# A change to a kernel

A Trainium2 kernel in raw Bass. Each change is traced through the code before it is run; then its result is given, and at the end why.

## The inputs

From the reference program:

~~~python
D_MODEL = 1024
BATCH = 1
SEQ = 512
DEPTH = 2
N_MIXERS = 2
PLE_DIM = 256
ATT_HEADS = 16
ATT_HEAD_DIM = 64
ATT_WIDTH = ATT_HEADS * ATT_HEAD_DIM
QUERY_BLOCK = 128
REC_HEADS = 8
REC_KEY_DIM = 128
REC_VAL_DIM = 128
REC_WIDTH = REC_HEADS * REC_KEY_DIM
REC_VWIDTH = REC_HEADS * REC_VAL_DIM
CHUNK = 64
N_ATT_LAYERS = (DEPTH + 1) // 2
N_REC_LAYERS = DEPTH // 2
EPS = 1e-6
DEPTH_2 = 1
GRID_W = 64
F32 = jnp.float32
HY_WIDTH = D_MODEL // 4
NA_HEAD_DIM = 64
NA_WIDTH = D_MODEL // 2
NA_HEADS = NA_WIDTH // NA_HEAD_DIM
POOL_WIDTH = D_MODEL // 4
POOL_WINDOWS = (2, 4, 8, 16)
POOL_GROUPS = len(POOL_WINDOWS)
POOL_GROUP_DIM = POOL_WIDTH // POOL_GROUPS
IN_WIDTH = 3 * HY_WIDTH + 3 * NA_WIDTH + POOL_WIDTH
SHORT_CONV = 3
FILTER_EMB = 33
FILTER_BANDS = (FILTER_EMB - 1) // 2
FILTER_HIDDEN = 64
DECAY_FAST = 0.3
DECAY_SLOW = 1.5
DECAY_TARGET = 1e-2
NA_KH_MAX = 8
NA_KW = 16
N_EXPERTS = 16
EC_CAPACITY = 2
EXPERT_FF = 2 * D_MODEL
_drawn_inputs = setup_inputs
def setup_inputs(seed=0):
    out = dict(first_inputs(seed))
    for name, value in second_inputs(seed + 1).items():
        if name != "x":
            out[name + "_2"] = value
    return out
def setup_inputs(seed=0):
    import zlib
    import numpy as np
    out = dict(_drawn_inputs(seed))
    spreads = {}
    factors = {'norm1_g_2': 3.758,
     'hy_short_b_2': 5.734,
     'hy_f_b1_2': 7.269,
     'hy_f_b2_2': 6.978,
     'hy_f_freq_2': 8.0,
     'na_rpb_2': 8.0,
     'mix_norm_g_2': 5.281,
     'norm2_g_2': 6.831,
     'final_g_2': 2.952}
    for name, (base, spread) in spreads.items():
        noise = np.random.default_rng([zlib.crc32(name.encode()), seed]).standard_normal(out[name].shape)
        drawn = base * np.exp(spread * noise) if base else spread * noise
        out[name] = __import__('jax').numpy.asarray(drawn.astype(out[name].dtype))
    for name, factor in factors.items():
        out[name] = (out[name] * factor).astype(out[name].dtype)
    return out
~~~

## The kernel

This version passes the check below. Parts that the changes do not touch are left out, as marked.

~~~python
from contextlib import ExitStack
import numpy as np
import concourse.bass as bass
from concourse import mybir
F32 = mybir.dt.float32
I32 = mybir.dt.int32
ALU = mybir.AluOpType
ACT = mybir.ActivationFunctionType
AX = mybir.AxisListType.X
P = 128
T = 512
TT = T // P
D = 1024
KT = D // P
EPS = 1e-6
AH, AD = 16, 64
RH = 8
# ... lines 18 to 20 left out
RPB_ROWS, RPB_COLS = 15, 31
NE = 16
CAP = 64
FF = 2048
PAIRS = NE // 2
WRING = 8
MOE_BANKS = 4
# ... lines 28 to 32 left out
def constants():
# ... lines 34 to 50 left out
        half = 1 << level
        t = np.arange(P // 2)
        for odd in range(2):
# ... lines 54 to 69 left out
    decay = np.exp(-lin[:, None] * deltas[None, :])
    decay = np.concatenate([decay, decay], axis=1)[token]
# ... lines 72 to 80 left out
        self.jobs, self.banks = jobs, banks
# ... lines 82 to 89 left out
    def bank(self, name):
        return self.banks[self.index[name] % len(self.banks)]
    def nth(self, name):
        return self.index[name] + 1
    def drained(self, name):
        return self.drain_sem[self.reader[name]], self.rank[name]
# ... lines 96 to 119 left out
SPECTRA = [(tag, j, part) for tag in ("H", "Z") for j in range(2) for part in range(2)]
def psum_jobs():
    def rows(name, first, second):
        yield (*name, 0), first
        yield (*name, 1), second
    def pre(n, i):
        yield from rows(("u", n, i), "dve", "dve")
# ... lines 127 to 140 left out
    def tail(layer, middle=()):
        def turned(i):
            yield from rows(("h", layer, i), "act", "dve")
        def ple(i):
# ... lines 145 to 147 left out
        out, gate = list(row_joint("out", layer, 4)), list(row_joint("gate", layer, 2))
# ... lines 149 to 180 left out
        for part in "abcd":
# ... lines 182 to 226 left out
    def out2(i, half):
# ... lines 228 to 238 left out
        for part in range(2):
# ... lines 240 to 243 left out
        for part in range(2):
# ... lines 245 to 264 left out
    for i in range(1, TT):
        yield from out2(i, 0)
        yield from rows(("u", 3, i - 1), "dve", "act")
        yield from out2(i, 1)
        yield ("router", i - 1), "dve"
    yield from rows(("u", 3, TT - 1), "dve", "act")
    yield ("router", TT - 1), "dve"
    yield ("aff",), "dve"
    yield ("slot",), "dve"
LAST = NE - 4
# ... lines 275 to 281 stand in the diff
    if (_kind == "up" and _r < 6 and _r % 2 == 1) or (_kind == "down" and _r < 3):
        FREED_EARLY[_kind, _e, _r] = len(FREED_EARLY) + 1
def moe_jobs():
    def gathered(q):
        for half in range(2):
            yield ("xs", q, half), "dve"
        yield ("affs", q), "dve"
# ... lines 289 to 313 left out
    for half in range(2):
        yield ("y", NE - 1, half), "act"
        yield from added(PAIRS - 1, (half,))
def two_blocks(nc, a, out):
    ctx = ExitStack()
    with ctx:
        def sb(name, cols, dt=F32, rows=P):
            return ctx.enter_context(nc.sbuf_tensor(name, [rows, cols], dt))
        def sem(name):
            return ctx.enter_context(nc.semaphore(name))
        arena = sb("arena", 49152)
        def cut(off, *dims, rows=P):
            n = int(np.prod(dims))
            v = arena[0:rows, off:off + n]
            if len(dims) == 2:
                return v.rearrange("p (a b) -> p a b", a=dims[0])
            if len(dims) == 3:
                return v.rearrange("p (a b c) -> p a b c", a=dims[0], b=dims[1])
            return v
        H = cut(0, TT, D)
        UT0, UT = cut(28672, KT, T), cut(12288, KT, T)
        tri = [0, 128, 384, 768]
        v0 = cut(32768, TT, D)
# ... lines 337 to 358 left out
        i1 = cut(28672, TT, D)
# ... lines 360 to 371 left out
        decay, hs, fh = cut(32768, TT, T), cut(34816, TT, T), cut(47104, TT, T)
# ... lines 373 to 383 left out
        prob2 = [16384, 16384 + 896]
        pt2 = [18176, 18176 + 1024]
# ... lines 386 to 391 stand in the diff
        xs = [cut(40960 + 1024 * n, KT, P) for n in range(2)]
        hT = [cut({NE - 3: 40960, NE - 1: 41984}.get(e, 43008), 16, CAP) for e in range(NE)]
        sil = [cut(44032 + 512 * n, 512) for n in range(2)]
        hrow = cut(45056, 4, 512)
        ohp = cut(47104, TT, P)
        yrow, ohT = cut(47616, D), cut(48640, T)
        rows_out, last_junk = cut(32768, TT, D), cut(44032, 512)
# ... lines 399 to 403 left out
        slot_of = tab[:, P + 2 * T + WIN + CAP:P + 2 * T + WIN + CAP + 1]
        cols = sb("cols", 93)
# ... lines 406 to 408 left out
        gain_mix = cols[:, 32:40]
        hyw = [cols[:, 40 + 6 * n:46 + 6 * n] for n in range(4)]
# ... lines 411 to 417 stand in the diff
        nmx = small[:, 32:40]
        rs = small[:, 40:48]
        rinv = small[:, 48:52]
# ... lines 421 to 432 stand in the diff
        bf = sb("bf", 1)
        fpar = sb("fpar", 3)
        row = sb("row", D)
        poolw = sb("poolw", 2 * P)
        fw = sb("fw", 64 + 64)
        banks = [ctx.enter_context(nc.psum_tensor(f"bank{n}", [P, T], F32)) for n in range(8)]
        filled, by_act, by_dve = sem("filled"), sem("drained_act"), sem("drained_dve")
        led = Ledger(list(psum_jobs()), banks, by_act, by_dve)
        nth, drained = led.nth, led.drained
# ... lines 442 to 445 left out
        y_squared, h_squared = sem("y_squared"), sem("h_squared")
# ... lines 447 to 460 stand in the diff
        joint_loaded = {}
        for s in range(4):
            for n, (tag, c0) in enumerate((("q0", 0), ("k0", D), ("g0", 3 * D))):
                if s < 2:
                    joint_loaded[tag, s] = sem(f"joint_{tag}_{s}")
                for half in range(2):
                    slabs[(tag, s, half)] = (w_cols(wa, c0 + 512 * half + P * s, P), KT, P,
                                             12288 + 6144 * (s % 2) + 2048 * n + 1024 * half,
                                             ("g0", s - 2, "d") if s >= 2 else None, joint_loaded[tag, s % 2])
        half_slabs(("out", 0), a["att_w_out"], (12288, 16384), (("g0", 2, "d"), ("q0", 3, "d")))
        half_slabs(("gate", 0), a["ple_w_gate"][0], (36864, 20480), (("k0", 3, "d"), ("g0s", 7)))
# ... lines 472 to 479 stand in the diff
        rec_slab("g1", 0, 6144, ("i1", 7, 1))
# ... lines 481 to 483 left out
        rec_slab("f1", 3, 6144, ("g1", 1))
        rec_slab("q1", 3, 32768, ("q1", 3))
# ... lines 486 to 494 stand in the diff
            slab(("dft", n), rows_of(a["dft"][n]), TT, T // 2, 8192 + 1024 * n, ("out", 1, 4, 1))
        slab(("hy", 1), w_cols(wi, 512, 256), KT, 256, 16384, ("out", 1, 4, 1))
        slab(("pool", 0), w_cols(wi, 2304, 256), KT, 256, 18432, ("out", 1, 4, 1))
        slab(("q2", 0), w_cols(wi, 768, 256), KT, 256, 24576, ("gate", 1, 7, 1))
        slab(("k2", 0), w_cols(wi, 1280, 256), KT, 256, 26624, ("gate", 1, 7, 1))
        slab(("v2", 0), w_cols(wi, 1792, 512), KT, 512, 20480, ("gate", 1, 7, 1))
        slab(("hy", 0), w_cols(wi, 0, 512), KT, 512, 4096, 2 * TT)
# ... lines 502 to 514 left out
        def row_weights(tag, layer):
            return [cut(slabs[(tag, layer, half)][3], KT, T) for half in range(2)]
# ... lines 517 to 524 stand in the diff
            return [cut(slabs[(tag, j, half)][3], KT, P) for half in range(2)]
        moe_filled, moe_act, moe_dve = sem("moe_filled"), sem("moe_drained_act"), sem("moe_drained_dve")
        moe = Ledger(list(moe_jobs()), banks[4:4 + MOE_BANKS], moe_act, moe_dve)
        ff_filled, sil_ready, h_ready2 = sem("gate_up_filled"), sem("silu_ready"), sem("hidden_ready")
# ... lines 529 to 531 left out
        scratch_written = sem("scratch_written")
        dma_row = sem("row_loaded")
# ... lines 534 to 539 stand in the diff
        router_loaded = sem("router_loaded")
        zc_loaded = sem("zc_loaded")
# ... lines 542 to 572 left out
        def _(sp):
# ... lines 574 to 576 left out
            for name, (src, kt, n, at, after, loaded) in slabs.items():
# ... lines 578 to 581 left out
                if name == ("bias",):
                    sp.wait_ge(scratch_written, 32 * NH)
                    for group in range(16):
                        half, r = divmod(group, 8)
                        rows = bass.AP(a["bias_rows"].tensor, 8 * 32 * RPB_ROWS * half + 32 * r,
# ... lines 587 to 595 left out
            def expert_slab(n):
                kind, e, r = EXPERT_SLABS[n]
# ... lines 598 to 609 left out
            def slab_free(n):
                kind, e, r = EXPERT_SLABS[n]
                if n < LOOSE:
                    sp.wait_ge(w_read, n + 5)
                elif kind == "up" and r < 6:
                    sp.wait_ge(w_read, FREED_EARLY[kind, e, r | 1] + 8)
                elif kind == "up":
                    sp.wait_ge(ff_filled, 4 * e + 4)
                elif r < 3:
                    sp.wait_ge(w_read, FREED_EARLY[kind, e, r] + 8)
                else:
                    sp.wait_ge(moe_filled, moe.nth(("y", e)))
            for n in range(len(EXPERT_SLABS)):
                if n == 0:
                    sp.wait_ge(filled, nth(("k2", NH // 2 - 1)))
                elif n == 1:
                    sp.wait_ge(filled, nth(("conv", 1)))
                elif n == 2:
                    sp.wait_ge(hy_squared, 2)
# ... lines 629 to 634 stand in the diff
                    sp.dma_start(loose[0], gate_row).then_inc(last_loaded[0], 16)
                    for half in range(2):
                        sp.dma_start(loose[1 + half], up_row[:, 1024 * half:1024 * half + 1024]).then_inc(last_loaded[0], 16)
                    sp.wait_ge(filled, nth(("router", TT - 1)))
# ... lines 639 to 642 left out
                if n < WRING - 1:
                    for part in range(2):
                        sp.dma_start(dst[:, :, part, :], src[part]).then_inc(w_loaded[n], 16)
                elif n < WRING + 4:
                    rows = shape[0] // 2
                    for half in range(2):
                        if n >= WRING:
                            sp.wait_ge(w_read, 2 * (n - WRING) + half + 1)
                        sp.dma_start(dst[:, rows * half:rows * half + rows, :], src[:, rows * half:rows * half + rows, :]
                                     ).then_inc(w_loaded[n % WRING], 16)
                elif n >= len(EXPERT_SLABS) - 4:
                    sp.dma_start(dst[:, 0:4, :], src[0]).then_inc(w_loaded[n % WRING], 16)
                    sp.dma_start(dst[:, 4:8, :], src[1]).then_inc(last_loaded[n - len(EXPERT_SLABS) + 4], 16)
# ... lines 656 to 665 left out
        def _(pool):
            roots = [0]
            def tile_root(c):
                roots[0] += 1
                pool.wait_ge(mean_set, roots[0])
                pool.tensor_tensor(tile_rstd[:, c:c + 1], tile_mean[:, c:c + 1], minus_half, ALU.pow).then_inc(root_set, 1)
                pool.wait_ge(root_set, roots[0])
# ... lines 673 to 834 left out
        def _(pe):
# ... lines 836 to 871 left out
            def pre(n, i, src):
                pe.wait_ge(scaled, 4 * n + i + 1)
                tile_transposes(("u", n), i, src)
# ... lines 875 to 1051 left out
                row_product(("i1", 1, 1), tile_1r[:, 0:4, :], wlo[:, 0:4, :])
                row_product(("i1", 2, 0), UT[:, 4:8, 0:P], wlo[:, 4:8, :])
                row_product(("i1", 2, 1), tile_1r[:, 4:8, :], wlo[:, 4:8, :])
# ... lines 1055 to 1059 left out
                row_product(("i1", 4, 1), tile_3r, t4)
# ... lines 1061 to 1311 left out
            pe.wait_ge(*led.freed(("aff",)))
# ... lines 1313 to 1325 left out
            def expert_weights(n, *shape):
                extra = 1 + (n % WRING < 4 and n >= WRING)
                pe.wait_ge(w_loaded[n % WRING], 16 * (n // WRING + 1 + extra))
                return cut(wring[n % WRING], *shape)
            def moe_bank(name):
                if moe.reused(name):
# ... lines 1332 to 1342 stand in the diff
                bank = moe_bank(("affs", q))
                for n in range(2):
# ... lines 1345 to 1352 stand in the diff
                gather_blocks(("xs", q, 0), 0, 4)
                gather_blocks(("xs", q, 1), 4, 4)
                gather_affinities(q)
            def scatter(q, halves=(0, 1)):
                pe.wait_ge(*moe.drained(("y", NE - 1, halves[0]) if q == PAIRS - 1 else ("y", 2 * q + 1)))
                pe.wait_ge(*moe.drained(("where", q)))
                for i in range(TT):
                    for half in halves:
                        bank = moe_bank(("add", q, i, half))
                        pe.matmul(bank[:, :], ohT[:, P * i:P * i + P], yrow[:, 512 * half:512 * half + 512], start=True, stop=True
                                  ).then_inc(moe_filled, 1)
            def where(q):
# ... lines 1365 to 1369 left out
                mm.then_inc(moe_filled, 1)
            def down(e):
# ... lines 1372 to 1384 stand in the diff
            gather_blocks(("xs", 0, 0), 0, 2)
            pe.wait_ge(*moe.drained(("xs", 0, 0)))
            for k in range(KT):
                if k == LOOSE:
                    pe.wait_ge(last_loaded[0], 48)
                else:
                    wgu = expert_weights(SLAB_NUMBER["up", 0, k], 1 + (k < 4), 2, FF // (1 + (k < 4)))
                if k == 2:
                    gather_blocks(("xs", 0, 1), 2, 2)
                    gather_affinities(0)
                    pe.wait_ge(*moe.drained(("xs", 0, 1)))
                if k == 3:
                    gather_blocks(("xs", 0, 2), 4, 4)
                if k == 4:
                    pe.wait_ge(*moe.drained(("xs", 0, 2)))
# ... lines 1400 to 1450 left out
            for half in range(2):
                bank = moe_bank(("y", NE - 1, half))
                for b in range(4):
                    part, late = divmod(b, 2)
                    slab_ = 2 * half + part
                    pe.wait_ge(*moe.drained(("hT", NE - 1, b)))
                    if late:
                        pe.wait_ge(last_loaded[slab_], 64 if slab_ == 0 else 16)
                    else:
                        wd = expert_weights(len(EXPERT_SLABS) - 4 + slab_, 8, 512)
# ... lines 1461 to 1465 left out
                mm.then_inc(moe_filled, 1)
                scatter(PAIRS - 1, (half,))
        @block.scalar
        def _(act):
            junk_free = []
            def y_squares(layer, i):
# ... lines 1472 to 1474 left out
                act.activation(junk, y[layer][:, i, :], ACT.Square, scale=1.0 / 32.0, accum_out=tile_ss[:, 2 * i:2 * i + 1]
                               ).then_inc(y_squared, 1)
                junk_free[:] = [(y_squared, 4 * layer + i + 1)]
# ... lines 1478 to 1483 stand in the diff
                act.activation(dst, H[:, i, :], ACT.Square, scale=1.0 / 32.0,
                               accum_out=tile_ss[:, 8 + i:9 + i]).then_inc(h_squared, 1)
                h_total[0] += 1
                if dst is junk:
                    junk_free[:] = [(h_squared, h_total[0])]
            def copy(dst, name, src=None, scale=1.0, func=ACT.Identity):
                act.wait_ge(filled, nth(name))
                bank = led.bank(name)
                act.activation(dst, bank[:, :] if src is None else src(bank), func, scale=scale).then_inc(by_act, 1)
# ... lines 1493 to 1500 left out
            def joint_gate(j):
                act.wait_ge(*drained(("g0", j, "d")))
                for slot in range(2):
                    ins = act.activation(g0[slot], g0[slot], ACT.Silu)
# ... lines 1505 to 1513 left out
            def tail(layer):
                rows = y[layer]
# ... lines 1516 to 1616 left out
            def head_squares(h):
# ... lines 1618 to 1621 left out
                for i in range(TT):
                    ins = act.activation(osq1[:, i, :], bank[:, P * i:P * i + P], ACT.Square, accum_out=ss[:, i:i + 1])
# ... lines 1624 to 1682 left out
            for m in range(1, NH // 2 + 1):
# ... lines 1684 to 1694 left out
                if m == NH // 2:
                    for n in range(2):
                        act.wait_ge(yh_ready, n + 1)
                        act.activation(mixT2[:, n, :], hy[:, n, 0:T], ACT.Identity, scale=gain_mix[:, n:n + 1]).then_inc(mix_scaled, 1)
                        act.activation(sq_hy[:, n, :], hy[:, n, 0:T], ACT.Square).then_inc(hy_squared, 1)
                act.wait_ge(filled, nth(("o2", m - 1)))
                act.wait_ge(prod_ready, 1)
                act.activation(token_order(sq_na[:, m - 1, :]), strip_major(led.bank(("o2", m - 1))[:, :]), ACT.Square
# ... lines 1703 to 1709 stand in the diff
            def weighted(e):
                if e >= 2 and e % 2 == 0:
                    act.wait_ge(moe_filled, moe.nth(("add", e // 2 - 1, TT - 1, 1)))
                act.wait_ge(moe_filled, moe.nth(("y", e)))
                act.wait_ge(*moe.drained(("affs", e // 2)))
                slots = slice(64 * (e % 2), 64 * (e % 2) + 64)
# ... lines 1716 to 1729 stand in the diff
                    act.wait_ge(moe_filled, moe.nth(("hT", e, b)))
                    bank = moe.bank(("hT", e, b))
# ... lines 1732 to 1738 left out
            act.wait_ge(*moe.drained(("affs", PAIRS - 1)))
            for half in range(2):
                act.wait_ge(moe_filled, moe.nth(("y", NE - 1, half)))
# ... lines 1742 to 1748 stand in the diff
                    if half or i:
                        act.wait_ge(last_squared, TT * half + i)
                    act.activation(last_junk, H[:, i, 512 * half:512 * half + 512], ACT.Square, scale=1.0 / 32.0,
                                   accum_out=tile_ss[:, 2 * i + half:2 * i + half + 1]).then_inc(last_squared, 1)
            act.wait_ge(final_in, 1)
            for i in (2, 3):
                act.wait_ge(rows_gained, TT + i + 1)
                act.activation(rows_out[:, i, :], rows_out[:, i, :], ACT.Identity, scale=tile_rstd[:, i:i + 1]).then_inc(last_scaled, 1)
        @block.vector
        def _(dve):
            steps = [0]
            def step(ins):
                steps[0] += 1
                ins.then_inc(dve_step, 1)
                dve.wait_ge(dve_step, steps[0])
            tile_roots = [0]
            def tile_root(c, first, second):
                tile_roots[0] += 1
                r, m, t = tile_rstd[:, c:c + 1], tile_mean[:, c:c + 1], tile_tmp[:, c:c + 1]
                if second is None:
                    dve.tensor_scalar(m, first, EPS, None, ALU.add).then_inc(mean_set, 1)
                else:
                    dve.tensor_scalar(m, first, second, EPS, ALU.add, ALU.add).then_inc(mean_set, 1)
                dve.wait_ge(mean_set, tile_roots[0])
                dve.wait_ge(root_set, tile_roots[0])
                step(dve.scalar_tensor_tensor(t, r, m, r, ALU.mult, ALU.mult))
                step(dve.tensor_scalar(t, t, -0.5, 1.5, ALU.mult, ALU.add))
                step(dve.tensor_tensor(r, r, t, ALU.mult))
                return r
# ... lines 1778 to 1780 left out
            def pre(n, i, dst):
                r = h_root(n, i)
                dve.tensor_scalar(dst, H[:, i, :], r, None, ALU.mult).then_inc(scaled, 1)
            def transposed(tag, i, half, dst, gain, strips=False):
# ... lines 1785 to 1790 left out
                elif strips:
                    for j in range(4):
                        out_ = dst[:, 4 * half + j, :].rearrange("p (s r c) -> p s r c", s=8, r=8)[:, :, 2 * i:2 * i + 2, :]
                        ins = dve.tensor_scalar(out_, bank[:, j, :].rearrange("p (r s c) -> p s r c", r=2, s=8),
# ... lines 1795 to 1864 left out
                    dve.tensor_tensor(i1[:, t, 0:512], led.bank(("i1", 2, t))[:, :], i1_first[t], ALU.add).then_inc(by_dve, 1)
# ... lines 1866 to 1887 left out
                    return dve.tensor_tensor(dst, led.bank(("i1", p, t))[:, :], more, ALU.add)
# ... lines 1889 to 1903 left out
                    add(i1[:, 2 + t, lo], 7, t, i1[:, 2 + t, lo]).then_inc(by_dve, 1)
            def row_weight(tag, layer, n):
# ... lines 1906 to 1915 stand in the diff
                    elif layer == 0:
                        dve.wait_ge(*drained(("k0", 3, "d")))
                    else:
                        dve.wait_ge(filled, nth(("g1", RH - 1)))
                    ins = dve.tensor_tensor(t2, hi[:, 0:4, :], lo[:, 0:4, :], ALU.add)
                elif n == 1:
                    dve.wait_ge(filled, nth((tag, layer, 1, 1)))
                    dve.wait_ge(*weights_summed(tag, layer, 2))
                    ins = dve.tensor_tensor(lo[:, 0:4, :], hi[:, 4:8, :], t2, ALU.subtract)
                else:
# ... lines 1926 to 1928 left out
                    ins = dve.tensor_tensor(t4 if tag == "gate" else lo[:, 4:8, :], lo[:, 4:8, :], t2, ALU.subtract)
                ins.then_inc(w_summed, 1)
            def input_weight(n):
                lo, hi = [cut(slabs[("i1", half)][3], KT, T) for half in range(2)]
# ... lines 1933 to 1939 stand in the diff
                    dve.wait_ge(*weights_summed("i1", 0, 1))
                    ins = dve.tensor_tensor(t2, hi[:, 4:8, :], t1, ALU.subtract)
                elif n == 4:
                    dve.wait_ge(filled, nth(("gate", 0, 7, 1)))
                    dve.wait_ge(*weights_summed("i1", 0, 2))
                    ins = dve.tensor_tensor(t4, lo[:, 4:8, :], t2, ALU.subtract)
                else:
                    ins = dve.tensor_tensor(hi[:, 0:4, :], hi[:, 4:8, :], hi[:, 0:4, :], ALU.subtract)
                ins.then_inc(w_summed, 1)
            def tail(layer, xT, gain, mix_ready, middle=None, strips=False):
# ... lines 1950 to 1953 left out
                def token_sums(tag, x, ns):
                    a11, a12, a21, a22 = x[:, 0:4, 0:256], x[:, 4:8, 0:256], x[:, 0:4, 256:512], x[:, 4:8, 256:512]
                    for n in ns:
                        if n == 1:
                            ins = dve.tensor_tensor(row_s1, a21, a22, ALU.add)
                        elif n == 3:
                            dve.wait_ge(*rows_added(tag, layer, 1))
                            ins = dve.tensor_tensor(a21, a11, a21, ALU.subtract)
                        elif n == 2:
                            dve.wait_ge(*rows_added(tag, layer, 3))
                            dve.wait_ge(filled, nth((tag, layer, 1, 1)))
                            ins = dve.tensor_tensor(a11, row_s1, a11, ALU.subtract)
                        else:
                            dve.wait_ge(*rows_added(tag, layer, 2))
                            dve.wait_ge(filled, nth((tag, layer, 2, 1)))
                            ins = dve.tensor_tensor(a12, a12, a11, ALU.subtract)
# ... lines 1970 to 2020 left out
                def ple(i):
# ... lines 2022 to 2026 left out
                        dve.tensor_tensor(g[:, c], led.bank(("ple", layer, i, half))[:, :], g[:, c], ALU.mult).then_inc(by_dve, 1)
# ... lines 2028 to 2030 left out
                def rows(i):
# ... lines 2032 to 2148 left out
            for m in range(KT + 1):
                if m >= 1:
                    for n in range(2):
                        h = 2 * m - 2 + n
                        row_inverses(h, None)
                        for i in range(TT):
                            pr = cut(prob0[n] + tri[i], P * (i + 1))
                            ins = dve.tensor_scalar(pr, pr, rinv[:, i:i + 1], None, ALU.mult)
# ... lines 2157 to 2192 left out
            def exponents(h, levels=range(LEVELS)):
# ... lines 2194 to 2196 left out
                for level in levels:
# ... lines 2198 to 2202 left out
                    ins = dve.tensor_tensor(ev[:, :, 0, :], mid, bv[:, :, 0, :], ALU.subtract)
# ... lines 2204 to 2213 left out
            def head_scores(h):
# ... lines 2215 to 2219 left out
                for odd, same in enumerate((ident, ident[:, ::-1])):
                    ins = dve.tensor_tensor(sT[:, odd::2, :], bank[:, :].rearrange("p (c t) -> p c t", c=TT)[:, odd::2, :],
# ... lines 2222 to 2256 left out
                dve.tensor_tensor(onorm, led.bank(("o1", h))[:, :].rearrange("p (c t) -> p c t", c=TT),
                                  r[:, :, None].broadcast_to([P, TT, P]), ALU.mult).then_inc(by_dve, 1)
# ... lines 2259 to 2268 left out
            def late_gate(h):
                dst = mixT[1][:, h, :]
                dve.wait_ge(*drained(("t1", h)))
                dve.wait_ge(*drained(("g1", h)))
# ... lines 2273 to 2287 left out
            def sum_filter_weights():
                wa, wb, d = fwout[:, 0:256], fwout[:, 256:512], sine_r[:, 0:256]
                dve.wait_ge(zc_loaded, 32)
                step(dve.tensor_tensor(d, wa, wb, ALU.subtract))
# ... lines 2292 to 2298 stand in the diff
                dve.wait_ge(*drained(("fh3", TT - 1)))
                first, second = fh[0:1, 0, 0:256], fh[0:1, 0, 256:512]
# ... lines 2301 to 2346 left out
                dve.tensor_tensor(hy[:, 2 + m, 0:T], tmpA, tmpB, ALU.mult).then_inc(z_ready, 1)
                dve.wait_ge(z_ready, m + 1)
# ... lines 2349 to 2355 stand in the diff
                m, r0 = g // 2, 64 * (g % 2)
                rr = slice(r0, r0 + 64)
# ... lines 2358 to 2371 left out
            def strip_scores(m):
# ... lines 2373 to 2376 left out
                for b in range(2):
                    for n in range(2):
# ... lines 2379 to 2381 left out
                        for s in (2 * b, 2 * b + 1):
                            w, at = strip_w[s], strip_w[s - 1] if s % 2 else 0
                            ins = dve.tensor_tensor_reduce(cut(prob2[n] + strip_at[s], w), led.bank(("s2", h, b))[:, at:at + w],
# ... lines 2385 to 2391 left out
            def unfolded(n, dst):
                tag, j, part = SPECTRA[n]
                even, odd, c = led.bank(SPECTRA[n])[:, 0:256], odd_sum[n % 2], slice(256 * part, 256 * part + 256)
# ... lines 2395 to 2417 left out
            for m in range(1, NH // 2 + 1):
                for n in range(2):
                    h = 2 * m - 2 + n
                    row_inverses(AH + h, None)
                    for s in range(4):
                        pr = cut(prob2[n] + strip_at[s], strip_w[s])
                        ins = dve.tensor_scalar(pr, pr, rinv[:, s:s + 1], None, ALU.mult)
# ... lines 2425 to 2460 left out
            def out_rows(i, half):
                c = slice(512 * half, 512 * half + 512)
                for g in (0, 2, 1):
                    dve.wait_ge(filled, nth(("out2", i, half, g)))
                    ins = dve.scalar_tensor_tensor(H[:, i, c], led.bank(("out2", i, half, g))[:, :], rstd[:, 3 * i + g:3 * i + g + 1],
                                                   H[:, i, c], ALU.mult, ALU.add)
                    ins.then_inc(by_dve, 1)
# ... lines 2468 to 2473 stand in the diff
                                  ).then_inc(by_dve, 1)
            out_rows(0, 0)
            out_rows(0, 1)
# ... lines 2477 to 2488 stand in the diff
            step(dve.tensor_reduce(rmax, av, AX, ALU.max))
            dve.tensor_tensor(av, av, rmax[:, :, None].broadcast_to([P, TT, NE]), ALU.subtract).then_inc(rt_in, 1)
# ... lines 2491 to 2496 left out
            dve.wait_ge(*drained(("aff",)))
# ... lines 2498 to 2512 left out
            def gathered_blocks(name, first, count):
                dve.wait_ge(moe_filled, moe.nth(name))
                bank = moe.bank(name)
                dve.tensor_tensor(xs[name[1] % 2][:, first:first + count, :],
                                  bank[:, 0:P * count].rearrange("p (k s) -> p k s", k=count),
                                  gain_rows[:, first:first + count][:, :, None].broadcast_to([P, count, P]),
                                  ALU.mult).then_inc(moe_dve, 1)
            def slot_affinities(q):
# ... lines 2521 to 2527 stand in the diff
                slot_affinities(q)
                if q + 1 < PAIRS:
                    picks(q + 1)
            def add_rows(q, i, half):
                dve.wait_ge(moe_filled, moe.nth(("add", q, i, half)))
                c = slice(512 * half, 512 * half + 512)
                dve.tensor_tensor(H[:, i, c], H[:, i, c], moe.bank(("add", q, i, half))[:, :], ALU.add).then_inc(moe_dve, 1)
            def place(q):
                dve.wait_ge(moe_filled, moe.nth(("where", q)))
                dve.tensor_scalar(ohT, moe.bank(("where", q))[:, :], slot_of, None, ALU.is_equal).then_inc(moe_dve, 1)
            picks(0)
            gathered_blocks(("xs", 0, 0), 0, 2)
            gathered_blocks(("xs", 0, 1), 2, 2)
# ... lines 2541 to 2547 stand in the diff
                            add_rows(e // 2 - 1, f, half)
# ... lines 2549 to 2560 stand in the diff
            place(PAIRS - 1)
            dve.wait_ge(dma_row, 48)
            def gained(i, half):
                c = slice(512 * half, 512 * half + 512)
                dve.wait_ge(*moe.drained(("add", PAIRS - 1, i, half)))
                dve.tensor_tensor(rows_out[:, i, c], H[:, i, c], row[:, c], ALU.mult).then_inc(rows_gained, 1)
# ... lines 2567 to 2574 left out
            dve.scalar_tensor_tensor(m, tile_ss[:, 0:8:2], EPS, tile_ss[:, 1:8:2], ALU.add, ALU.add).then_inc(last_mean, 1)
# ... lines 2576 to 2589 left out
def kernel(**inputs):
# ... lines 2591 to 2619 left out
    a["bias_rows"] = nc.dram_tensor("bias_rows", (NH, 2, 8, 32 * RPB_ROWS), F32, kind="Internal").ap()
# ... lines 2621 to 2624 left out
~~~

## The check

Each version is built for the chip and then run in the instruction-level simulator with its race detector on. The run must end, and the outputs must be finite and agree with the reference within bounds. A version can fail by a data race, a semaphore race, a deadlock, NaN or inf, wrong values, a read of memory that it has not written, or a refusal by the build. The simulator fills memory that was never written with NaN and refuses most reads of bytes that still belong to an earlier tile. The race detector takes semaphore waits and drains, with what follows from them, as order. Queue order serves between TensorE's matmuls and transposes, except in the row-tile case below; on another engine it does not order a compute instruction's write after an earlier compute instruction's read, whatever the distance. It also counts as data races, when nothing orders them, two engines on one PSUM bank and 32-partition quadrant, reads included; two matmuls from different row tiles of one tiling mode into one bank and quadrant; and two Pool instructions in which different Q7 cores both read or both write the same 16 partitions, the cores being counted from each operand's start partition. A wait on an engine's compute instruction covers its earlier compute instructions. Most reads of SBUF or PSUM bytes last written under another tensor's name are refused, padding included.

## Change 1, to the kernel above

~~~diff
--- before.py
+++ after.py
@@ -275,7 +275,8 @@
 EXPERT_ORDER = [(kind, e) for e in range(LAST) for kind in ("up", "down")]
 EXPERT_ORDER += [(kind, e) for kind in ("up", "down") for e in range(LAST, NE)]
 LOOSE = 6
-EXPERT_SLABS = [(kind, e, r) for kind, e in EXPERT_ORDER for r in range(8 if kind == "up" else 4) if (kind, e, r) != ("up", 0, LOOSE)]
+EXPERT_SLABS = [(kind, e, r) for kind, e in EXPERT_ORDER for r in range(8 if kind == "up" else 4)
+                if (kind, e, r) not in (("up", 0, LOOSE), ("down", 0, 1))]
 SLAB_NUMBER = {name: n for n, name in enumerate(EXPERT_SLABS)}
 FREED_EARLY = {}
 for _kind, _e, _r in EXPERT_SLABS:
@@ -386,6 +387,7 @@
         mixT2 = cut(8192, KT, T)
         sq_hy, sq_pool, sq_na = cut(40960, 2, T), cut(45584, 2, T), cut(47104, NH // 2, T)
         hn, hnT = cut(32768, TT, D), cut(36864, KT, T)
+        loose_down, row_junk = cut(32768, 4, D), cut(45056, D)
         affT, scratchT, selT, posT = [cut(off, T, rows=NE) for off in (47104, 48640, 45568, 45056)]
         loose = [cut(41984, FF), cut(44032, 1024), cut(46080, 1024)]
         wring = [12288, 4096, 28672, 16384, 20480, 24576, 8192, 36864]
@@ -411,7 +413,7 @@
         skip = cols[:, 64:66]
         lb0, lb1 = cols[:, 66:74], cols[:, 74:82]
         rgain = cols[:, 82:83]
-        small = sb("small", 284)
+        small = sb("small", 352)
         ss, rstd = small[:, 0:12], small[:, 12:24]
         mx = small[:, 24:32]
         mx_last = small[:, 200:208]
@@ -421,12 +423,12 @@
         lw = [small[:, 52 + 8 * n:60 + 8 * n] for n in range(5)]
         eb1 = small[:, 92:96]
         aff = small[:, 96:160]
-        pos = small[:, 160:224]
+        pos = small[:, 284:348]
         rmax, rsumr = small[:, 224:228], small[:, 228:232]
         top8 = small[0:NE, 232:240]
         mean, root = small[:, 240:252], small[:, 252:264]
         minus_half, inv_256, inv_512 = small[:, 264:265], small[:, 265:266], small[:, 266:267]
-        affs = [small[:, 267 + 2 * n:269 + 2 * n] for n in range(2)]
+        affs = [small[:, 267:271], small[:, 348:352]]
         tile_ss, tile_mean, tile_rstd, tile_tmp = [small[:, c:c + 12] for c in (272, 160, 172, 184)]
         wfl = sb("wfl", KT * AH)
         w_small = wfl[:, :].rearrange("p (k n) -> p k n", k=KT)
@@ -447,14 +449,22 @@
         h_mixed, h_done = sem("h_mixed"), sem("h_done")
         misc = sem("misc_loaded")
         scaled = sem("rows_scaled")
-        slabs = {}
-        def slab(name, src, kt, n, at, after):
-            slabs[name] = (src, kt, n, at, after, sem("_".join(str(x) for x in ("loaded", *name))))
+        slabs, slab_turn = {}, {}
+        def slab(name, src, kt, n, at, after, follows=None):
+            if follows is None:
+                slabs[name] = (src, kt, n, at, after, sem("_".join(str(x) for x in ("loaded", *name))))
+                slab_turn[name] = 1
+            else:
+                slabs[name] = (src, kt, n, at, after, slabs[follows][-1])
+                slab_turn[name] = slab_turn[follows] + 1
+        def slab_landed(name):
+            return slabs[name][-1], 16 * slab_turn[name]
         def w_cols(w, c0, n):
             return w[:, c0:c0 + n].rearrange("(k p) n -> p k n", p=P)
-        def half_slabs(tag, w, places, after, c0=0):
+        def half_slabs(tag, w, places, after, c0=0, follows=None):
             for s in range(2):
-                slab((*tag, s), w_cols(w, c0 + 512 * s, 512), KT, 512, places[s], after[s])
+                slab((*tag, s), w_cols(w, c0 + 512 * s, 512), KT, 512, places[s], after[s],
+                     None if follows is None else (*follows, s))
         wa, wr, wi = a["att_w_in"], a["rec_w_in"], a["w_in_2"]
         p_cols = lambda layer: a["ple_w_proj"][layer].rearrange("(k p) n -> p k n", p=P)
         half_slabs(("v0",), wa, (4096, 8192), (None, None), 2 * D)
@@ -472,8 +482,8 @@
         slab(("ple", 0), p_cols(0), 2, D, 24576, ("o0", 7))
         def rec_slab(tag, pair, at, after):
             c0 = {"q1": 0, "f1": D, "g1": 3 * D}[tag] + 256 * pair
-            slab((tag, pair), w_cols(wr, c0, 256), KT, 256, at, after)
-        half_slabs(("i1",), wr, (4096, 8192), (("out", 0, 4, 1), ("gate", 0, 5, 1)), 2 * D)
+            slab((tag, pair), w_cols(wr, c0, 256), KT, 256, at, after, (tag, pair - 2) if pair >= 2 and (tag, pair) != ("g1", 3) else None)
+        half_slabs(("i1",), wr, (4096, 8192), (("out", 0, 4, 1), ("gate", 0, 5, 1)), 2 * D, ("v0",))
         rec_slab("f1", 0, 32768, TT)
         rec_slab("q1", 0, 34816, TT)
         rec_slab("f1", 1, 4096, ("i1", 7, 1))
@@ -486,9 +496,9 @@
         rec_slab("g1", 1, 34816, ("f1", 5))
         rec_slab("g1", 2, 4096, ("q1", 5))
         rec_slab("g1", 3, 6144, ("f1", 7))
-        half_slabs(("out", 1), a["rec_w_out"], (32768, 8192), (("g1", 3), ("o1", RH - 1)))
-        half_slabs(("gate", 1), a["ple_w_gate"][1], (20480, 24576), (("o1", RH - 1),) * 2)
-        slab(("ple", 1), p_cols(1), 2, D, 36864, ("o1", RH - 1))
+        half_slabs(("out", 1), a["rec_w_out"], (32768, 8192), (("g1", 3), ("o1", RH - 1)), 0, ("out", 0))
+        half_slabs(("gate", 1), a["ple_w_gate"][1], (20480, 24576), (("o1", RH - 1),) * 2, 0, ("gate", 0))
+        slab(("ple", 1), p_cols(1), 2, D, 36864, ("o1", RH - 1), ("ple", 0))
         rows_of = lambda x: x.rearrange("(k p) n -> p k n", p=P)
         slab(("decay",), rows_of(a["decay"]), TT, T, 32768, ("out", 1, 4, 1))
         for n in range(2):
@@ -517,8 +527,8 @@
         def quarter(x, k, late, t):
             return x[:, 4 * k:4 * k + 4, P * (2 * late + t):P * (2 * late + t) + P]
         def need_slab(pe, name):
-            _, kt, n, at, _, loaded = slabs[name]
-            pe.wait_ge(loaded, 16)
+            _, kt, n, at, _, _ = slabs[name]
+            pe.wait_ge(*slab_landed(name))
             return cut(at, kt, n)
         def need_joint(engine, tag, j):
             engine.wait_ge(joint_loaded[tag, j % 2], 32 * (j // 2 + 1))
@@ -534,6 +544,7 @@
         out_written = sem("out_written")
         loop_ready = sem("onehot_ready")
         router_scaled, last_loaded = sem("router_scaled"), [sem(f"last_down_slab{b}") for b in range(4)]
+        down_loaded, rows_kept = sem("loose_down_slab"), sem("rows_kept")
         last_squared, last_mean, last_root, last_scaled = sem("last_squared"), sem("last_mean"), sem("last_root"), sem("last_scaled")
         rows_gained = sem("rows_gained")
         pT_loaded = sem("p_loaded")
@@ -629,6 +640,7 @@
                 elif n == 3:
                     sp.wait_ge(filled, nth(("o2", NH // 2 - 1)))
                 elif n == 4:
+                    sp.dma_start(loose_down, a["w_down_2"][0][512:1024, :].rearrange("(p k) n -> p k n", p=P)).then_inc(down_loaded, 16)
                     sp.wait_ge(filled, nth(("out2", 3, 1, 1)))
                 elif n == 7:
                     gate_row, up_row = [first_rows(tag, LOOSE) for tag in ("w_gate_2", "w_up_2")]
@@ -1332,11 +1344,14 @@
                     pe.wait_ge(*moe.freed(name))
                 return moe.bank(name)
             def gather_blocks(name, first, count):
+                rows = H if name[1] < 2 else hn
+                if name[1] == 2:
+                    pe.wait_ge(rows_kept, 1)
                 bank = moe_bank(name)
                 for k in range(count):
                     kq, odd = divmod(first + k, 2)
                     for i in range(TT):
-                        mm = pe.matmul(bank[:, P * k:P * k + P], hn[:, i, 256 * kq + odd:256 * kq + 256:2], ohp[:, i, :],
+                        mm = pe.matmul(bank[:, P * k:P * k + P], rows[:, i, 256 * kq + odd:256 * kq + 256:2], ohp[:, i, :],
                                        start=(i == 0), stop=(i == TT - 1))
                 mm.then_inc(moe_filled, 1)
             def gather_affinities(q):
@@ -1345,8 +1360,8 @@
                     e = 2 * q + n
                     for i in range(TT):
                         for part in range(2):
-                            mm = pe.matmul(bank[64 * part:64 * part + 64, n:n + 1], ohp[:, i, CAP * n:CAP * n + CAP],
-                                           aff[:, NE * i + e:NE * i + e + 1], start=(i == 0), stop=(i == TT - 1))
+                            mm = pe.matmul(bank[64 * part:64 * part + 64, 2 * n:2 * n + 2], ohp[:, i, CAP * n:CAP * n + CAP],
+                                           small[:, 96 + NE * i + e:177 + i:80 - (NE - 1) * i - e], start=(i == 0), stop=(i == TT - 1))
                 mm.then_inc(moe_filled, 1)
             def gather(q):
                 pe.wait_ge(picks_ready, q + 1)
@@ -1372,13 +1387,17 @@
                 bank = moe_bank(("y", e))
                 for b in range(4):
                     pe.wait_ge(*moe.drained(("hT", e, b)))
-                    wd = expert_weights(SLAB_NUMBER["down", e, b], 4, D)
+                    if (e, b) == (0, 1):
+                        pe.wait_ge(down_loaded, 16)
+                        wd = loose_down
+                    else:
+                        wd = expert_weights(SLAB_NUMBER["down", e, b], 4, D)
                     for j in range(4):
                         for half in range(2):
                             mm = pe.matmul(bank[64 * half:64 * half + 64, :], hT[e][:, 4 * b + j, :],
                                            wd[:, j, 512 * half:512 * half + 512],
                                            start=(b == 0 and j == 0), stop=(b == 3 and j == 3))
-                    if b < 3:
+                    if b < 3 and (e, b) != (0, 1):
                         mm.then_inc(w_read, 1)
                 mm.then_inc(moe_filled, 1)
             pe.wait_ge(picks_ready, 1)
@@ -1478,6 +1497,8 @@
             h_total = [0]
             def h_squares(i, ready, dst=junk):
                 act.wait_ge(*ready)
+                if dst is row_junk and i:
+                    act.wait_ge(h_squared, h_total[0])
                 if dst is junk:
                     for free in junk_free:
                         act.wait_ge(*free)
@@ -1703,7 +1724,7 @@
                                ).then_inc(na_squared, 1)
             copy(mean, ("stat",), src=lambda b: b[:, 0:12])
             for i in range(TT):
-                h_squares(i, drained(("out2", i, 1, 1)), hn[:, i, :])
+                h_squares(i, drained(("out2", i, 1, 1)), row_junk)
                 copy(hnT[:, 4:8, P * i:P * i + P], ("u", 3, i, 1), src=lambda b: b[:, :].rearrange("p (k t) -> p k t", k=4))
             act.wait_ge(rt_in, 1)
             act.activation(aff, aff, ACT.Exp).then_inc(rt_exp, 1)
@@ -1716,14 +1737,16 @@
                 for half in range(2):
                     part = slice(64 * half, 64 * half + 64)
                     ins = act.activation(yrow[slots, 512 * half:512 * half + 512], moe.bank(("y", e))[part, :], ACT.Identity,
-                                         scale=affs[(e // 2) % 2][part, e % 2:e % 2 + 1])
+                                         scale=affs[(e // 2) % 2][part, 2 * (e % 2):2 * (e % 2) + 1])
                 ins.then_inc(moe_act, 1)
             for e in range(NE):
+                act.wait_ge(*moe.drained(("affs", e // 2)))
                 for f in range(4):
                     act.wait_ge(ff_filled, 4 * e + f + 1)
                     if e or f >= 2:
                         act.wait_ge(h_ready2, 4 * e + f - 1)
-                    act.activation(sil[f % 2][64:P, :], banks[f][0:64, :], ACT.Silu).then_inc(sil_ready, 1)
+                    act.activation(sil[f % 2][64:P, :], banks[f][0:64, :], ACT.Silu,
+                                   scale=affs[(e // 2) % 2][0:64, 2 * (e % 2) + 1:2 * (e % 2) + 2]).then_inc(sil_ready, 1)
                 for b in range(4):
                     if b == 0 and 1 <= e <= LAST:
                         act.wait_ge(moe_filled, moe.nth(("y", e - 1)))
@@ -1742,7 +1765,7 @@
                 for c in range(2):
                     part, at = slice(64 * c, 64 * c + 64), 512 * half + 256 * c
                     ins = act.activation(yrow[64:P, at:at + 256], moe.bank(("y", NE - 1, half))[part, 0:256], ACT.Identity,
-                                         scale=affs[(PAIRS - 1) % 2][part, 1:2])
+                                         scale=affs[(PAIRS - 1) % 2][part, 2:3])
                 ins.then_inc(moe_act, 1)
                 for i in range(TT):
                     act.wait_ge(*moe.drained(("add", PAIRS - 1, i, half)))
@@ -1906,10 +1929,10 @@
                 lo, hi = row_weights(tag, layer)
                 t2, t4 = row_t2[layer], row_t4[layer]
                 if n == 3:
-                    dve.wait_ge(slabs[(tag, layer, 1)][-1], 16)
+                    dve.wait_ge(*slab_landed((tag, layer, 1)))
                     ins = dve.tensor_tensor(hi[:, 0:4, :], hi[:, 4:8, :], hi[:, 0:4, :], ALU.subtract)
                 elif n == 2:
-                    dve.wait_ge(slabs[(tag, layer, 0)][-1], 16)
+                    dve.wait_ge(*slab_landed((tag, layer, 0)))
                     dve.wait_ge(*weights_summed(tag, layer, 3))
                     if tag == "gate":
                         dve.wait_ge(filled, nth(("out", layer, 6, 1)))
@@ -1933,7 +1956,7 @@
                 t1, t2, t4 = i1_weights
                 if n == 1:
                     for half in range(2):
-                        dve.wait_ge(slabs[("i1", half)][-1], 16)
+                        dve.wait_ge(*slab_landed(("i1", half)))
                     dve.wait_ge(filled, nth(("out", 0, 4, 1)))
                     ins = dve.tensor_tensor(t1, hi[:, 0:4, :], lo[:, 0:4, :], ALU.subtract)
                 elif n == 2:
@@ -2292,7 +2315,7 @@
                 step(dve.tensor_tensor(wa, wa, wb, ALU.add))
                 dve.tensor_copy(wb, d).then_inc(fw_summed, 1)
             def filter_rows():
-                dve.wait_ge(slabs[("decay",)][-1], 16)
+                dve.wait_ge(*slab_landed(("decay",)))
                 for i in range(TT):
                     dve.wait_ge(filled, nth(("fh3", i)))
                     dve.tensor_tensor(fh[:, i, :], led.bank(("fh3", i))[:, :], decay[:, i, :], ALU.mult).then_inc(by_dve, 1)
@@ -2349,7 +2372,7 @@
             for m in range(2):
                 taps(m, hy[:, 4 + m, 0:T], tmpA)
             dve.wait_ge(*drained(("pool", 1)))
-            dve.wait_ge(slabs[("count",)][-1], 16)
+            dve.wait_ge(*slab_landed(("count",)))
             step(dve.memset(psum_t[:, 0:9], 0.0))
             step(dve.memset(tmpB, 1.0))
             for g, w in enumerate((2, 4, 8, 16)):
@@ -2468,6 +2491,9 @@
                     dve.wait_ge(*drained(("out2", i, half, g)))
             def raw_turned(i):
                 copy(hnT[:, 0:4, P * i:P * i + P], ("u", 3, i, 0), src=lambda b: b[:, :].rearrange("p (k t) -> p k t", k=4))
+            def row_root(i):
+                dve.wait_ge(h_squared, 13 + i)
+                tile_root(4 + i, tile_ss[:, 8 + i:9 + i], None)
             def logits(i):
                 dve.wait_ge(filled, nth(("router", i)))
                 dve.tensor_scalar(aff[:, NE * i:NE * i + NE], led.bank(("router", i))[:, 0:NE], tile_rstd[:, 4 + i:5 + i], None, ALU.mult
@@ -2477,12 +2503,12 @@
             for i in range(1, TT):
                 out_rows(i, 0)
                 raw_turned(i - 1)
-                pre(3, i - 1, hn[:, i - 1, :])
+                row_root(i - 1)
                 out_rows(i, 1)
                 logits(i - 1)
             raw_turned(TT - 1)
             step(dve.memset(scratchT, 1.0))
-            pre(3, TT - 1, hn[:, TT - 1, :])
+            row_root(TT - 1)
             logits(TT - 1)
             av = aff.rearrange("p (i e) -> p i e", i=TT)
             dve.wait_ge(*drained(("router", TT - 1)))
@@ -2521,7 +2547,7 @@
                 if q >= 2:
                     dve.wait_ge(*moe.drained(("y", 2 * q - 3)))
                 dve.wait_ge(moe_filled, moe.nth(("affs", q)))
-                dve.tensor_copy(affs[q % 2], moe.bank(("affs", q))[:, 0:2]).then_inc(moe_dve, 1)
+                dve.tensor_copy(affs[q % 2], moe.bank(("affs", q))[:, 0:4]).then_inc(moe_dve, 1)
             def gathered(q):
                 gathered_blocks(("xs", q, 0), 0, 4)
                 gathered_blocks(("xs", q, 1), 4, 4)
@@ -2541,7 +2567,15 @@
             slot_affinities(0)
             gathered_blocks(("xs", 0, 2), 4, 4)
             picks(1)
+            def keep_rows():
+                dve.wait_ge(moe_filled, moe.nth(("y", 0)))
+                for i in range(TT):
+                    ins = dve.tensor_copy(hn[:, i, :], H[:, i, :])
+                ins.then_inc(rows_kept, 1)
             for e in range(NE):
+                dve.wait_ge(*moe.drained(("affs", e // 2)))
+                if e == 2:
+                    dve.wait_ge(rows_kept, 1)
                 for f in range(4):
                     if e >= 2 and e % 2 == 0 and e < NE - 2:
                         for half in range(2):
@@ -2549,12 +2583,15 @@
                     if e >= 1 and f == 0:
                         dve.wait_ge(moe_filled, moe.nth(("hT", e - 1, 3)))
                     dve.wait_ge(sil_ready, 4 * e + f + 1)
-                    dve.tensor_tensor(hrow[64:P, f, :], banks[f][64:P, :], sil[f % 2][64:P, :], ALU.mult
-                                      ).then_inc(h_ready2, 1)
+                    dve.scalar_tensor_tensor(hrow[64:P, f, :], banks[f][64:P, :],
+                                             affs[(e // 2) % 2][64:P, 2 * (e % 2) + 1:2 * (e % 2) + 2],
+                                             sil[f % 2][64:P, :], ALU.mult, ALU.mult).then_inc(h_ready2, 1)
                 if e % 2 == 0 and e < NE - 2:
                     place(e // 2)
                 if e % 2 == 1 and e < NE - 1:
                     gathered(e // 2 + 1)
+                if e == 1:
+                    keep_rows()
             for i in range(TT):
                 for half in range(2):
                     add_rows(PAIRS - 2, i, half)
~~~

### Trace

1. Hunks in order.
- `EXPERT_SLABS` also drops ("down", 0, 1).
- `loose_down` at 32768 (4096 columns, the range of `hn`); `row_junk` at 45056..46080.
- `small` 284 to 352; `pos` to 284:348; `affs` to 267:271 and 348:352.
- `slab` may share a semaphore through `follows`; `slab_landed` gives the count. i1 follows v0, rec pairs 2 and 3 (not g1 3) follow pair-2, out/gate/ple 1 follow layer 0.
- `down_loaded`, `rows_kept`; a DMA at n == 4.
- `gather_blocks` reads `H` for q < 2, otherwise `hn`; `gather_affinities` writes two columns per expert; `down` uses `loose_down` and skips one `w_read`.
- ACT: squares into `row_junk`, scaled Silu, new affinity columns.
- DVE: `slab_landed` waits, `row_root` for `pre(3, ...)`, copy of 4 columns, `keep_rows`, scaled product.

2. Slab numbering. n = 0..5 are up 0 r0..5, 6 is up r7, 7 is down 0 r0, 8 and 9 are down r2 and r3, 10 is up 1 r0. Slots for n < 8 are as before. Waits: n = 7 needs 16*(0+1+1) = 32, from two half loads. n = 8: slot 0 has 32 + 32 = 64, against 16*(1+1+2) = 64. n = 12: 32 + 16 = 48, against 48. n = 16: 80 against 80. The total is 190; the last four are 186..189 in slots 2..5, one 16 each on `w_loaded`, the other on `last_loaded`; slab 0 there reaches 48 + 16 = 64. All agree.

3. Do the releases shift? `FREED_EARLY` is built from the shortened list: up 0 gives 1, 2, 3; down r0 is 4, r2 is 5. `if b < 3 and (e, b) != (0, 1)` drops exactly one increment, so down r2 is waited at 13 and raised as the next after 12. n = 11 is now up 1 r1 and takes the half-row branch that up 1 r0 took before. The `expert_slab` shapes are left out, but the pairing `r | 1` treats both alike. Its release 2*3+half+1 = 7, 8 still concerns slot 3.

4. Shared semaphores. The danger that the Trainium skill names under DMA is two transfers in flight on one semaphore. f1 3 issues after g1 1; is f1 1 already waited for? f1 1 sits at 4096, and the later slab g1 2 goes to 4096 after q1 5, which places q1 2 between them. Its own line, and those of f1 2 and q1 1, are left out. q1 3 issues after ("q1", 3), so PE has used q1 1. g1 2 issues behind SP's earlier wait for ("g1", 1), so g1 0 was consumed. i1 issues after ("out", 0, 4, 1), out 1 after ("g1", 3), and gate 1 and ple 1 after o1 7, all long after their partners' waits. g1 3 is excluded: g1 1 might still be unwaited there. Turn 2 waits for 32 in PE and DVE. The printed part is ordered.

5. Early write of `loose_down`. SP issues it after waits on k2, conv 1, `hy_squared` 2 and the last o2. `decay`, `hs` and `fh` at 32768..36864 fed work that precedes conv. Other tenants of the range are left out. ACT no longer writes squares into `hn`, and `pre` no longer writes it, so the DMA has no later overlapping writer until `keep_rows`. Rows 512:1024 are r = 1. The `(p k)` layout against `hT` cannot be tested, since the matching slab line is left out; the up side similarly interleaves rows.

6. `row_junk`. It overlaps `sq_pool` (45584..46608), which PE reads for stat; ACT does `copy(mean, ("stat",))` first, and that waits for the fill. It misses `loose` (41984..45056, 46080..47104). For i = 1 ACT waits `h_squared` at 13 before overwriting. `posT` and `selT` come after DVE's waits 13..16. Closed.

7. `row_root(i)` waits 13 + i: twelve earlier squares plus this one. It makes `tile_rstd` column 4 + i, the one `logits` reads. Pool's matching list is left out, but the count of roots is unchanged. Is the lost `scaled` increment awaited? `pre` on PE is its only printed waiter, and the raw rows take the u3 path; `picks_ready` orders H.

8. The strided operand. i = 0, e = 0: start 96, step 80, stop 177 gives columns 96 and 176. i = 1, e = 7: 119, step 58, gives 177. i = 3, e = 15: 159, step 20, gives 179; 199 lies past stop 180. `tile_rstd` starts at 172, so 176 + i is the root. The old `pos` at 160:224 would have covered it; the new place is clear of `tile_ss` 272:284 and affs 348:352. Four columns per part are written in full before the copy of 0:4. The n = 1 start clears bits after group n = 0 is complete; the parts are in different quadrants.

9. Algebra. xs is now H times gain; gate enters Silu with scale rstd, up is multiplied by rstd: right. Column 2*(e%2)+1 is rstd and 2*(e%2) the affinity; expert 15 uses 2:3. The DVE product has one PSUM tensor, with in1 and scalar both at partition 64, so the quadrants agree.

10. Are affs read before or after they should be? ACT and DVE both wait for drained ("affs", e // 2); for e = 2 that comes in `gathered(1)` at e = 1. Overwrite at q = 2 waits for y 1 drained; y 1 depends on hidden rows, hence on the DVE products of e = 1 and the Silus. q = 7 waits y 11, while expert 12 and 13 use the other buffer. The write-after-read order holds on DVE too.

11. `keep_rows`. After `gathered(1)` it waits for y 0, which ends PE's reading of `loose_down` and comes before hT 1 is finished. y 0 needs nothing that DVE does later, so no cycle shows. It copies H before `add_rows(0)`; `if e == 2: dve.wait_ge(rows_kept, 1)` orders the H writes after the reads. PE waits `rows_kept` for q = 2, while q = 1 read H before add 0 was filled, which DVE awaits. `rows_out` reuses the range piece by piece, each piece only after its own final add.

12. Space grows by 272 bytes of `small`; the total cannot be formed. Semaphores fall by about ten.

13. The riskiest access is the early DMA into 32768..36864, covered by SP's wait on `nth(("o2", NH // 2 - 1))` and its earlier waits; next is semaphore sharing among the rec slabs, covered by their `after` waits. No printed line shows a fault, so the forecast is a pass, with the unseen tenants as the remaining doubt.

Verdict before the run: it passes the check (chance of passing: 77 in 100).

### Result

The version passed the check. It also gave the right result on a Trainium2 chip.

## Why change 1 passed

A near version failed with a semaphore race:

~~~text
SemaphoreRace: PE (I-3180) waits for semaphore $139 loaded_g1_1 >= 16, which can be met by SP (I-127) (incremented it to 16) and also by SP (I-131) (incremented it to 32): on hardware the wait may pass after either.
~~~

From that version to this one:

~~~diff
--- before.py
+++ after.py
@@ -483,5 +483,5 @@
         def rec_slab(tag, pair, at, after):
             c0 = {"q1": 0, "f1": D, "g1": 3 * D}[tag] + 256 * pair
-            slab((tag, pair), w_cols(wr, c0, 256), KT, 256, at, after, (tag, pair - 2) if pair >= 2 else None)
+            slab((tag, pair), w_cols(wr, c0, 256), KT, 256, at, after, (tag, pair - 2) if pair >= 2 and (tag, pair) != ("g1", 3) else None)
         half_slabs(("i1",), wr, (4096, 8192), (("out", 0, 4, 1), ("gate", 0, 5, 1)), 2 * D, ("v0",))
         rec_slab("f1", 0, 32768, TT)
~~~

Where the first slab's wait counts the first DMA but not the second, a slab's semaphore can safely be reused only if the second DMA's increment is ordered after the first slab's wait, or after the first DMA's increment, which that wait counts. `follows` makes two slabs share a semaphore, and `slab_landed` asks for 16 on turn 1 and 32 on turn 2.

The weak spot is g1. `rec_slab("g1", 3, 6144, ("f1", 7))` waits only for an f1 product, and nothing in that wait shows that PE has already waited for g1 1, or that the g1 1 load has completed. `(tag, pair) != ("g1", 3)` gives g1 3 its own semaphore.

The near version lacked that term. Its message names `loaded_g1_1 >= 16`, met by SP I-127 (to 16) and by SP I-131 (to 32). These are the g1 1 and g1 3 loads, the only two slabs on that semaphore in the near version. The message states the deciding rule: the wait may pass after either. The Trainium skill's DMA page gives the chip mechanism: engine completions of two DMAs in flight on one semaphore can fill the count before the first has fully landed.

g1 2 may share, because SP has already waited for ("g1", 1), a head of pair 0. q1 3 issues after ("q1", 3), a head of pair 1. i1, out 1, gate 1 and ple 1 follow products that come much later than their partners' use.

The moved buffers also hold: `keep_rows` waits for y 0 before overwriting `loose_down`, and DVE waits for `rows_kept` before `add_rows` changes H.

The trace in hindsight. The forecast was right. Step 4 decided it: it named the g1 3 exclusion and its reason, "g1 1 might still be unwaited there", which the near version's message bears out. Step 5 holds one false detail: it places `fh` in 32768..36864, but `fh` is `cut(47104, TT, T)`, and of the three only `decay` and `hs` lie in that range; its conclusion about the early DMA does not depend on `fh`. Recounted and confirmed: 190 slabs, the loads 32, 64, 48 and 80, releases 12 and 13, operand columns 176, 177 and 179, 272 added bytes, and twelve shared semaphores less two new ones. Steps 3, 4, 5 and 7 rested partly on left-out lines: the slab shapes, the lines of f1 2, q1 1 and q1 2, other tenants of 32768..36864, the down layout and Pool's roots. The passing check and the right result on the chip settle those doubts for this version.

To carry over. When two DMA loads are made to share a completion semaphore and a wait counts the first load without the second, check for each pair that the second load's issue condition implies the first load's wait has already passed, or that the first load has completed. A wait on another product's progress, such as ("f1", 7) for g1 3, need not imply either.
